# A change to a kernel

A Trainium2 kernel in raw Bass. Each change is traced through the code before it is run; then its result is given, and at the end why.

## The inputs

From the reference program:

~~~python
D_MODEL = 1024
BATCH = 1
SEQ = 256
DEPTH = 2
GRID_W = 64
N_MEM = 256
EPS = 1e-6
POOL_WIDTH = D_MODEL // 2
POOL_GROUPS = 4
POOL_GROUP_W = POOL_WIDTH // POOL_GROUPS
POOL_WINDOWS = (2, 4, 8, 16)
MLA_HEADS = 8
MLA_NOPE = 64
MLA_ROPE = 32
MLA_V = 64
MLA_QK = MLA_NOPE + MLA_ROPE
Q_LORA = D_MODEL // 4
KV_LORA = D_MODEL // 8
ROPE_THETA = 10000.0
Q_BLOCK = 128
W_IN_EVEN = POOL_WIDTH + Q_LORA + KV_LORA + MLA_ROPE
MIX_EVEN = POOL_WIDTH + MLA_HEADS * MLA_V
NA_HEADS = 16
NA_HEAD_DIM = 64
NA_KH = 8
NA_KW = 16
NA_WIDTH = NA_HEADS * NA_HEAD_DIM
MEM_HEADS = 4
MEM_HEAD_DIM = D_MODEL // MEM_HEADS
D_FF = 4 * D_MODEL
N_A = DEPTH // 2
N_B = DEPTH - N_A
D_FF_2 = 2816
D_RNN = 1280
N_GATE_BLOCKS = 5
GATE_BW = D_RNN // N_GATE_BLOCKS
CONV_WIDTH = 4
LRU_C = 8.0
N_HEADS = 16
HEAD_DIM = D_MODEL // N_HEADS
DILATION_PAIRS = ((128, 1), (512, 4), (2048, 16))
N_GROUPS = len(DILATION_PAIRS)
DEEPNORM_ALPHA = float((2 * DEPTH) ** 0.25)
LN_EPS = 1e-5
NEG_INF = -1e30
def setup_inputs(seed=0):
    out = dict(first_inputs(seed))
    for name, value in second_inputs(seed + 1).items():
        if name != "x":
            out[name + "_2"] = value
    return out
def setup_inputs(seed=0):
    import zlib
    import numpy as np
    out = dict(_drawn_inputs(seed))
    spreads = {}
    factors = {'mix_norm_g': 3.968,
     'xattn_norm_g': 8.0,
     'mem_q_g': 8.0,
     'mem_tok_norm_g': 8.0,
     'mem_k_g': 8.0,
     'pool_scale': 4.604,
     'q_lora_g': 8.0,
     'kv_lora_g': 8.0,
     'mla_q_g': 8.0,
     'mla_k_g': 8.0,
     'na_q_g': 8.0,
     'na_k_g': 8.0,
     'na_rpb': 5.233,
     'rg_conv_b_2': 5.529,
     'rg_gate_b_2': 45.699}
    for name, (base, spread) in spreads.items():
        noise = np.random.default_rng([zlib.crc32(name.encode()), seed]).standard_normal(out[name].shape)
        drawn = base * np.exp(spread * noise) if base else spread * noise
        out[name] = __import__('jax').numpy.asarray(drawn.astype(out[name].dtype))
    for name, factor in factors.items():
        out[name] = (out[name] * factor).astype(out[name].dtype)
    return out
~~~

## The kernel

This version passes the check below. Parts that the changes do not touch are left out, as marked.

~~~python
from contextlib import ExitStack
import numpy as np
import concourse.bass as bass
from concourse import mybir
F32 = mybir.dt.float32
F32R = mybir.dt.float32r
ALU = mybir.AluOpType
ACT = mybir.ActivationFunctionType
AX = mybir.AxisListType
P = 128
S = 256
D = 1024
# ... lines 13 to 21 left out
EPS, LN_EPS = 1e-6, 1e-5
FC = 2816 // P
RC = 1280 // P
DILATIONS = (1, 4, 16)
REACH = 128
HEADS = 16
PAIRS = HEADS // 2
ALPHA = float(4 ** 0.25)
FIRST_MEAN = 4
RECENTRED_BY_DVE = (1, 1, 1, 1, 1, 3)
GELU_A, GELU_B = float(np.sqrt(2 / np.pi) * 0.044715), 1 / 0.044715
NEG = -1e30
RING = 4
SLOT = 11 * P
TRI = 3 * P
NA_COLS = 32 + NA_KW // 2
NA_KEYS = GRID_H * NA_COLS
NA_FROM = (0, GRID_W - NA_COLS)
STREAM = [("mem_k", 8, 1024, 8), ("mem_v", 8, 1024, 4), ("in_t", 4, 1024, 4), ("in_pool", 4, 1024, 2),
          ("uq", 2, 768, 4), ("ukv", 1, 1024, 4), ("out_e", 8, 1024, 8)]
for _l in (0, 1):
    if _l == 1:
        STREAM += [("na_q", 8, 1024, 8), ("na_k", 8, 1024, 8), ("na_v", 8, 1024, 4), ("out_o", 8, 1024, 8)]
    STREAM += [(f"mq{_l}", 8, 1024, 8), (f"mo{_l}", 8, 1024, 8)]
    for _h in (0, 1):
        STREAM += [(f"ff1_{_l}{_h}", 16, 1024, 16), (f"ff2_{_l}{_h}", 16, 1024, 8)]
for _l in (0, 1):
    for _f in (0, 1):
        if (_l, _f) == (1, 0):
            STREAM += [("kv_k", 8, 1024, 8), ("kv_v", 4, 1024, 2)]
        if (_l, _f) == (0, 1):
            STREAM += [("rg", 25, 1024, 20), ("rg_out", 8, 1280, 8)]
        if (_l, _f) == (1, 1):
            STREAM += [("kv_v2", 4, 1024, 2), ("dq", 24, 1024, 24), ("do", 8, 1024, 8)]
        STREAM += [(f"fi{_l}{_f}", 2 * FC, 1024, 2 * FC), (f"fo{_l}{_f}", 16, 1408, 8)]
def starts(table, col=1):
    at, out = 0, {}
    for row in table:
# ... lines 60 to 68 stand in the diff
UNITS = {row[0]: row[1] for row in STREAM}
CHUNKS = {row[0]: row[3] for row in STREAM}
WIDTH = [row[2] for row in STREAM for _ in range(row[1])]
TOTAL = len(WIDTH)
RMS = ["mt", "mix0", "xa0", "ff0", "mix1", "xa1", "ff1"]
INPUTS = RMS + ["b2", "ln0", "ln1", "ln2", "ln3", "ln4"]
IN0 = {name: DC * n for n, name in enumerate(INPUTS)}
ACT0 = starts([("lat", 3), ("pool", 4), ("mla", 4), ("mem0", 4), ("ff1_00", 16), ("ff1_01", 16), ("na", 8),
               ("mem1", 4), ("ff1_10", 16), ("ff1_11", 16), ("fi00", FC), ("conv", RC), ("lru", RC // 2),
               ("fi01", FC), ("fi10", FC), ("dil", 8), ("fi11", FC)])
NORM0 = starts([("mem_k", 4), ("lat", 1)])
VEC0 = starts([("mq0", 8), ("na", 16), ("mq1", 8)])
ONCE = {"mq0": 1, "na": 2, "mq1": 3}
PAIR0 = {"na": 0}
HEAD0 = starts([("mla", 8), ("mem0", 4), ("na", 16), ("mem1", 4), ("dil", 16)])
PROBS0 = starts([("mla", 8), ("mem0", 4), ("mem1", 4)])
HALF0 = starts([("ff1_00", 16), ("ff1_01", 16), ("ff1_10", 16), ("ff1_11", 16), ("fi00", 2 * FC), ("fi01", 2 * FC),
                ("fi10", 2 * FC), ("dq", 24), ("fi11", 2 * FC)])
NA_BANK = (4, 5, 0, 1)
NA_TURN_BANK = (6, 3)
NA_OUT_BANK = (7, 2)
LN_ACC = [ACC0[name] for name in ("fo00", "rg_out", "fo01", "fo10", "do", "fo11")]
PCOL = starts(PARAMS := [
    ("mix0", 8), ("mix1", 8), ("xa0", 8), ("xa1", 8), ("ff0", 8), ("ff1", 8), ("mt", 8), ("mq0", 2),
    ("mq1", 2), ("mk", 2), ("cq", 2), ("ckv", 1), ("ps", 4), ("mlaq", 1), ("mlak", 1), ("naq", 1),
    ("nak", 1), ("lng", 48), ("lnb", 48), ("cw", 40), ("cb", 10), ("gb", 20), ("lam", 10), ("poolw", 512)])
NPARAM = sum(n for _, n in PARAMS)
CCOL = starts(CONSTS := [("ident", 128), ("ones", 128), ("pick2", 30), ("pick1", 15), ("rot", 96), ("namask", 64),
                         ("cos", 256), ("sin", 256)])
NCONST = sum(n for _, n in CONSTS)
class Pos:
    def __init__(self, base, i=0, per=0):
        self.base, self.i, self.per = base, i, per
    def __call__(self, k=0):
        if isinstance(self.i, int):
            return self.base + k + self.i * self.per
        return self.i * self.per + (self.base + k)
    def shift(self, k):
# ... lines 107 to 126 left out
def build(nc, dram, out):
    ctx = ExitStack()
    with ctx:
# ... lines 130 to 142 left out
        act_hi, act_lo = act_both[:, :, 0, :], act_both[:, :, 1, :]
        big = sb("big", [P, 40, S])
# ... lines 145 to 152 left out
        ones = con[:, CCOL["ones"]:CCOL["ones"] + P]
# ... lines 154 to 280 left out
        act_hi_ready = sem("act_hi_ready")
        act_ready = sem("act_ready")
# ... lines 283 to 335 left out
        conv_done = sem("conv_done")
# ... lines 337 to 368 left out
        def rg_bank(i):
            return i if 4 <= i < 8 else (RC + i) % 4
        block_ = ctx.enter_context(nc.Block())
        @block_.sync
        def _(sp):
# ... lines 374 to 386 left out
            for name, n, width, _ in STREAM:
                size = 4 if n % 4 == 0 and name != "dq" else n
                for k, i in turns(sp, n, size, first=1):
                    for j in range(size):
# ... lines 391 to 395 left out
                        if name == "rg":
                            kind, nth = RG_ORDER[k + j]
                            source = dram["rg_" + kind][nth, :, :]
# ... lines 399 to 435 left out
        def _(pe):
# ... lines 437 to 546 left out
            def from_act(name, count=lambda k: k + 1):
                return lambda k: (act_ready, ACT0[name] + count(k))
# ... lines 549 to 570 left out
            def stats(name):
# ... lines 572 to 577 left out
                nc.tensor.matmul(pt[:, 4, 0:S], ones, summed[:, 0, :], start=True, stop=True).then_inc(stat_ready, 1)
# ... lines 579 to 583 left out
            def vec_sum_of(name, c):
                pe.wait_ge(vec_sq, VEC0[name] + c + 1)
                sq = y[:, c % 8, :]
                if c < 8:
                    h, heads = ((2 * c, con[:, CCOL["pick2"] + 14:CCOL["pick2"] + 16]) if name == "na"
                                else (c // 2, ones[:, 0:1]))
# ... lines 590 to 616 left out
            def mem_k_sums(g):
# ... lines 618 to 620 left out
                for c in range(2):
                    mm = nc.tensor.matmul(pt[:, 6 + g % 2, 0:S], ones, y[:, 2 * (g % 2) + c, :],
                                          start=(c == 0), stop=(c == 1))
                mm.then_inc(hsum_ready, 1)
            def attend(name, heads, score, turn, value, first=None):
                h0 = HEAD0[name]
                for s in range(heads + 3):
# ... lines 628 to 639 left out
                    if s >= 3:
                        h = s - 3
                        pe.wait_ge(turned_copied, h0 + h + 1)
                        if h >= 2:
                            pe.wait_ge(act_ready, ACT0[name] + h - 1)
# ... lines 645 to 660 left out
            ins, acts = (in_hi, in_lo), (act_hi, act_lo)
# ... lines 662 to 674 left out
            def latent_sums():
                pe.wait_ge(hsq_ready, NORM0["lat"] + 1)
                nc.tensor.matmul(pt[:, 6, 0:S], ones, big[:, 8, :], start=True, stop=False)
                nc.tensor.matmul(pt[:, 6, 0:S], ones, big[:, 9, :], start=False, stop=True)
                nc.tensor.matmul(pt[:, 6, S:2 * S], ones, big[:, 10, :], start=True, stop=True
# ... lines 680 to 694 left out
            def queries(t):
                for n in range(2):
# ... lines 697 to 699 left out
                    for k in range(2):
                        w = slice(k * 384, k * 384 + 384)
                        nc.tensor.matmul(o, act_hi[:, 8 + k, ts], w_hi[:, u % RING, w], start=(k == 0), stop=False)
                        nc.tensor.matmul(o, act_lo[:, 8 + k, ts], w_hi[:, u % RING, w], start=False, stop=False)
                        mm = nc.tensor.matmul(o, act_hi[:, 8 + k, ts], w_lo[:, u % RING, w], start=False, stop=(k == 1))
                    mm.then_inc(uq_done, 1)
            pe.wait_ge(act_ready, ACT0["pool"])
# ... lines 707 to 709 left out
            for part in range(2):
# ... lines 711 to 713 left out
                for t in range(2):
                    o, ts = pt[:, 4 + 2 * part + t, :], slice(t * P, t * P + P)
                    nc.tensor.matmul(o, act_hi[:, 10, ts], w_hi[:, u % RING, w], start=True, stop=False)
                    nc.tensor.matmul(o, act_lo[:, 10, ts], w_hi[:, u % RING, w], start=False, stop=False)
                    nc.tensor.matmul(o, act_hi[:, 10, ts], w_lo[:, u % RING, w], start=False, stop=True
# ... lines 719 to 770 left out
            def mla_value(p):
                v = chunks(big, 20, 4)
                pe.wait_ge(turned_copied, h_mla + 2 * p + 2)
                pe.wait_ge(act_ready, ACT0["mla"] + max(p - 1, 0))
# ... lines 775 to 900 left out
            def na_value(p):
                v = chunks(big, 16, 8)
                pe.wait_ge(turned_copied, h_na + 2 * p + 2)
                pe.wait_ge(act_ready, ACT0["na"] + p - 1)
# ... lines 905 to 930 left out
            def column_sums(bank, src, start):
                for t in range(2):
                    mm = nc.tensor.matmul(pt[:, bank + t, 0:64], src[:, t * P:t * P + P], ones[:, 0:64],
                                          start=start, stop=not start)
                return mm
            def broadcast_columns(bank, cols):
                for t in range(2):
                    mm = nc.tensor.matmul(pt[:, bank, t * P:t * P + P], cols[:, t:t + 1].broadcast_to([P, P]), ident,
                                          start=True, stop=True)
                return mm
            def into_layer_norm(name, kc, wait_src, n, first_k=0, wide=2, begun=0, beside=None):
                def each(m):
                    if m.base == FIRST_MEAN - 1:
                        pe.wait_ge(first_sum, (FIRST_MEAN - 1) * (n + 1))
                        nc.tensor.matmul(pt[:, 4, 0:S], minus_mean if kc <= RC else ones, mean_sum, start=True, stop=True
                                         ).then_inc(mean_ready, 1)
                project(name, kc, acts, wait_src, each=each, first_k=first_k, follows=kc > 8,
                        shift=(minus_mean, mean_sum) if kc <= RC else None, wide=wide, begun=begun)
# ... lines 949 to 964 left out
                elif n < 5:
                    for _ in range(4):
                        nc.tensor.matmul(pt[:, 3, :], act_hi[:, 0, 0:P], act_both[:, 1].rearrange("p t s -> p (t s)"),
# ... lines 968 to 996 left out
            for n, (kind, i) in enumerate(RG_ORDER):
# ... lines 998 to 1001 left out
                if kind == "gate":
                    pe.wait_ge(act_ready, ACT0["conv"] + 2 * i + 2)
                    if i:
                        pe.wait_ge(gate_tanh, 4 * i)
                    for q in range(4):
                        for k in range(2):
                            w = slice((2 * q + k) * P, (2 * q + k) * P + P)
                            mm = three(pt[:, 4 + q, 0:S], w_hi[:, slot, w], w_lo[:, slot, w],
                                       act_hi[:, 2 * i + k, :], act_lo[:, 2 * i + k, :], k == 0, k == 1)
                else:
                    if kind == "y" and 4 <= i < 8:
                        pe.wait_ge(gate_tanh, 2 * RC)
                    else:
                        pe.wait_ge(acc_free, m0 + (i - 3 if kind == "u" else i + 7 if i < 4 else i + 3))
                    b = i % 4 if kind == "u" else rg_bank(i)
# ... lines 1017 to 1021 left out
            into_layer_norm("rg_out", RC, from_act("lru", lambda k: k // 2 + 1), 1, first_k=RC)
# ... lines 1023 to 1057 left out
            def dil_value(p):
# ... lines 1059 to 1068 left out
                for t in range(2):
                    for c in range(2):
                        inverse = dil_esum[(2 * p + c) % 8][:, t:t + 1].broadcast_to([P, 64])
# ... lines 1072 to 1127 left out
        def _(act):
# ... lines 1129 to 1133 left out
            def split(u):
# ... lines 1135 to 1140 left out
                nc.scalar.activation(w_hi[:, u.slot(), w], raw[:, u.slot(), w], ACT.Copy).then_inc(hi_split, 1)
# ... lines 1142 to 1153 left out
            def prepare(name, src):
                for k in range(DC):
                    nc.scalar.activation(in_hi[:, k, :], src[:, k, :], ACT.Copy,
                                         scale=gain(name, k)).then_inc(in_hi_ready, 1)
            def mem_high(n):
                act.wait_ge(mem_landed[n], 16)
                for k in (2 * n, 2 * n + 1):
                    nc.scalar.activation(in_hi[:, k, :], spare[:, k, :], ACT.Copy,
                                         scale=gain("mt", k)).then_inc(in_hi_ready, 1)
            def half_units(part):
                w = slice(512 * part, 512 * part + 512)
                for u in range(2):
                    act.wait_ge(raw_landed[u] if part else half_landed[u], 16)
                    nc.scalar.activation(w_hi[:, u, w], raw[:, u, w], ACT.Copy
# ... lines 1168 to 1171 left out
            def next_input(name):
                def go(m):
                    k = m.base
                    act.wait_ge(acc_free, ACC0[PRODUCER[name]] + k + 1)
                    nc.scalar.activation(in_hi[:, k, :], x[:, k, :], ACT.Copy,
# ... lines 1177 to 1214 left out
            def attend(name, heads, exps, width, out_of):
                h0 = HEAD0[name]
                for s in range(1, heads + 4):
# ... lines 1218 to 1223 left out
                    if s >= 4:
# ... lines 1225 to 1227 left out
                        nc.scalar.activation(hi, o, ACT.Copy).then_inc(act_hi_ready, 1)
                    if 2 <= s < heads + 2:
# ... lines 1230 to 1233 left out
                        nc.scalar.activation(probs_t(h)[:, 0:width], pt[:, 6, 0:width], ACT.Copy
# ... lines 1235 to 1249 left out
            def na_copy(h):
                act.wait_ge(probs_turned, HEAD0["na"] + h + 1)
                act.wait_ge(heads_out, HEAD0["na"] + h // 2 * 2)
                nc.scalar.activation(na_probs_t(h), pt[:, NA_TURN_BANK[h % 2], :], ACT.Copy).then_inc(turned_copied, 1)
            def na_high(p):
                act.wait_ge(heads_out, HEAD0["na"] + 2 * p + 2)
                nc.scalar.activation(grid_rows(act_hi[:, p, :]), na_out(p), ACT.Copy).then_inc(act_hi_ready, 1)
# ... lines 1257 to 1277 left out
            def dil_copy(h):
                act.wait_ge(probs_turned, HEAD0["dil"] + h + 1)
                act.wait_ge(heads_out, HEAD0["dil"] + h // 2)
                nc.scalar.activation(dil_probs_t(h), pt[:, 6, 0:TRI], ACT.Copy).then_inc(turned_copied, 1)
            def query_half(n):
                act.wait_ge(unit_used, UNIT0["dq"] + n + 1)
                nc.scalar.activation(big[:, query_chunk(n), :], pt[:, query_bank(n), S:2 * S], ACT.Copy
# ... lines 1285 to 1287 left out
            def dil_spread(p):
                act.wait_ge(heads_out, HEAD0["dil"] + p + 1)
                nc.scalar.activation(big[:, 8 + p, :], pt[:, 7, S:2 * S], ACT.Copy).then_inc(dil_wide, 1)
            def dil_high(p):
                act.wait_ge(dil_scaled, p + 1)
                nc.scalar.activation(act_hi[:, DC + p, :], big[:, p, :], ACT.Copy).then_inc(act_hi_ready, 1)
# ... lines 1294 to 1331 left out
            link(nc.scalar.activation(sp_s, gain("lam", 0, RC), ACT.Abs))
# ... lines 1333 to 1364 left out
            def latents(m):
# ... lines 1366 to 1371 left out
                if m.base == 1:
                    act.wait_ge(head_normed, n + 1)
                    for k in range(3):
                        nc.scalar.activation(act_hi[:, 8 + k, :], big[:, 8 + k, :], ACT.Copy
                                             ).then_inc(act_hi_ready, 1)
            units("in_pool", after=latents)
            def queries(t):
# ... lines 1379 to 1382 left out
                for n in range(2):
                    nc.scalar.activation(q_tok[:, t, 4 * n:4 * n + 4, :],
                                         pt[:, 2 * t + n, 0:384].rearrange("p (h d) -> p h d", h=4), ACT.Copy
# ... lines 1386 to 1403 left out
            nc.scalar.activation(pooled[:, 0:512], pt[:, 6, :], ACT.Copy)
            nc.scalar.activation(pooled[:, 512:1024], pt[:, 7, :], ACT.Copy).then_inc(pool_read, 1)
            def mla_query_dims(p):
                act.wait_ge(queries_turned, p + 1)
                nc.scalar.activation(chunks(big, 4 + 2 * p, 2)[0:MLA_QK], pt[0:MLA_QK, p, :], ACT.Copy,
                                     scale=gain("mlaq", rows=MLA_QK)).then_inc(query_dims, 1)
            def mla_key_dims(p):
                act.wait_ge(keys_turned, p + 1)
                nc.scalar.activation(chunks(big, 12 + 2 * p, 2)[0:MLA_QK], pt[0:MLA_QK, 4 + p % 2, :], ACT.Copy
# ... lines 1413 to 1422 left out
            def mla_copy(h):
                act.wait_ge(probs_turned, HEAD0["mla"] + h + 1)
                act.wait_ge(heads_out, HEAD0["mla"] + h // 2 * 2)
                nc.scalar.activation(mla_probs_t(h), pt[:, 4 + h % 2, :], ACT.Copy).then_inc(turned_copied, 1)
            def mla_high(p):
                act.wait_ge(heads_out, HEAD0["mla"] + 2 * p + 2)
                nc.scalar.activation(act_hi[:, 4 + p, :], mla_out(p), ACT.Copy).then_inc(act_hi_ready, 1)
# ... lines 1430 to 1432 left out
            for g in range(4):
                nc.scalar.activation(act_hi[:, g, :], pt[:, 6 + g // 2, (g % 2) * S:(g % 2) * S + S],
                                     ACT.Copy, scale=gain("ps", g)).then_inc(act_hi_ready, 1)
# ... lines 1436 to 1463 left out
            def out_mem(h):
                return pt[:, 7 - 2 * (h % 2), :].rearrange("p (n s) -> p n s", n=2), act_hi[:, 2 * h:2 * h + 2, :], act_lo[:, 2 * h:2 * h + 2, :]
            def queries_after(name, norm, gained=False):
                def go(m):
                    root_at(norm)(m)
                    for c in range(3) if m.base == 3 else [m.base - 1] if m.base > 3 else []:
                        act.wait_ge(acc_free, ACC0[name] + c + 1)
                        vec_square("na" if name == "na_q" else name, c, 0)
                        if gained:
                            act.wait_ge(vec_sq, VEC0[name] + c + 1)
                            nc.scalar.activation(big[:, c, :], big[:, c, :], ACT.Copy, scale=gain(name, c % 2)
# ... lines 1475 to 1482 left out
            def mlp(l):
                for h in range(2):
                    name = f"ff1_{l}{h}"
                    r0 = HALF0[name]
                    def relu_half(m):
                        if not isinstance(m.i, int) or m.base + r0 >= 2:
                            act.wait_ge(relu_ready, m.shift(r0)(-1))
                        nc.scalar.activation(act_c[m.base % 2], pt[:, m.base % 4, S:2 * S], ACT.Copy
                                             ).then_inc(half_copied, 1)
                    def relu_hi(m):
                        act.wait_ge(relu_ready, m.shift(r0)(1))
                        nc.scalar.activation(act_hi[:, m(), :], act_a[m.base % 2], ACT.Square
                                             ).then_inc(act_hi_ready, 1)
                        act.wait_ge(act_ready, m.shift(ACT0[name])(-1))
# ... lines 1497 to 1546 left out
            for t in range(2):
                nc.scalar.activation(chunks(big, 16, 8)[:, 1024 * t + 512:1024 * t + 1024], pt[:, 2 + t, :], ACT.Copy,
# ... lines 1549 to 1567 left out
            def layer_norm(n, held, last=False):
# ... lines 1569 to 1571 left out
                nc.scalar.activation(ln_rest_wide, pt[:, 7, 0:S], ACT.Copy).then_inc(rest_copied, 1)
                def shift(out, k):
                    return nc.scalar.activation(out[:, k, :], y[:, k, :], ACT.Identity, bias=gain("lnb", n * DC + k))
                for k in range(DC):
# ... lines 1576 to 1578 left out
                    else:
                        shift(act_hi if n == 3 else in_hi, k).then_inc(in_hi_ready, 1)
# ... lines 1581 to 1588 left out
            def swiglu(l, f, n):
                q0 = [(0, 0), (0, 1), (1, 0), (1, 1)].index((l, f)) * FC
                m0 = ACC0[f"fi{l}{f}"]
                a0 = ACT0[f"fi{l}{f}"]
                def half(m):
                    p = Pos(m.base // 2, m.i, m.per // 2)
                    if m.base % 2 == 1:
                        act.wait_ge(act_ready, p.shift(a0)(-1))
                    nc.scalar.activation((act_c if m.base % 2 else act_b)[p.base % 2], pt[:, m.base % 4, S:2 * S],
                                         ACT.Copy).then_inc(half_copied, 1)
                def after(m):
                    p = Pos(m.base // 2, m.i, m.per // 2)
                    if m.base % 2 == 0:
                        act.wait_ge(acc_free, m.shift(m0)(1))
                        nc.scalar.activation(act_a[p.base % 2], act_b[p.base % 2], ACT.Silu).then_inc(silu_ready, 1)
                    else:
                        act.wait_ge(up_ready, p.shift(q0)(1))
                        nc.scalar.activation(act_hi[:, p(), :], act_c[p.base % 2], ACT.Copy).then_inc(act_hi_ready, 1)
                units(f"fi{l}{f}", before=half, after=after)
                units(f"fo{l}{f}", upm=2, after=ln_squares(n), hold=True)
                layer_norm(n, UNIT0[f"fo{l}{f}"] + 15 + RING, last=(l, f) == (1, 1))
            swiglu(0, 0, 0)
            act.wait_ge(const_ready, 3)
            def gates(n):
                if n:
                    act.wait_ge(gate_exp, 2 * n)
                for q in range(2):
                    nc.scalar.activation(act_a[q], pt[:, 4 + q, 0:S], ACT.Tanh, scale=0.5,
                                         bias=halfb[:, 2 * n + q:2 * n + q + 1]).then_inc(gate_tanh, 1)
                for q in range(2):
                    c = 2 * n + q
                    if n:
                        act.wait_ge(gated_in, c - 1)
                    nc.scalar.activation(act_b[q], pt[:, 6 + q, 0:S], ACT.Tanh, scale=0.5,
                                         bias=halfb[:, RC + c:RC + c + 1]).then_inc(gate_tanh, 1)
            def decays(n):
                act.wait_ge(gate_tanh, 4 * n + 2)
                for q in range(2):
                    c = 2 * n + q
                    nc.scalar.activation(big[:, 20 + c, :], act_a[q], ACT.Tanh, scale=half_decay[:, c:c + 1],
                                         bias=half_decay[:, c:c + 1])
                    nc.scalar.activation(lru_a(n)[:, q * S:q * S + S], act_a[q], ACT.Exp, scale=minus_decay[:, c:c + 1],
                                         bias=minus_decay[:, c:c + 1]).then_inc(gate_exp, 1)
            def lru_hi(p):
# ... lines 1633 to 1641 stand in the diff
                    nc.scalar.activation(chunks(big, 20 + 2 * p, 2), chunks(big, 20 + 2 * p, 2), ACT.Sqrt
                                         ).then_inc(lru_root, 1)
            def gelu(k):
                act.wait_ge(acc_free, ACC0["rg"] + RC + k)
                nc.scalar.activation(big[:, RC + k, :], pt[:, rg_bank(k), 0:S], ACT.Gelu_apprx_tanh
# ... lines 1647 to 1656 stand in the diff
                                         scale=gain("cw", 3 * RC + i)).then_inc(conv0, 1)
                if kind == "gate":
                    gates(i)
                split(Pos(u + RING))
                if kind == "u" and i == 2:
                    nc.scalar.activation(warm, eps, ACT.Tanh)
                if kind == "gate":
                    decays(i)
                if kind == "y" and i in (0, 2):
                    lru_roots(*((0, RC // 2 - 1) if i == 0 else (RC // 2 - 1, RC // 2)))
# ... lines 1667 to 1674 stand in the diff
            units("kv_k")
            units("kv_v")
            swiglu(1, 0, 3)
            act.wait_ge(ln_root, 4)
            act.dma_start(chunks(spare, 0, 8)[:, 0:3 * TRI], dram["dist"]).then_inc(dist_landed, 16)
            for q in (2, 3):
                split(Pos(UNIT0["kv_v2"] + q + RING))
            dil_attend()
            units("do", after=ln_squares(4), hold=True)
            layer_norm(4, UNIT0["do"] + 7 + RING)
            swiglu(1, 1, 5)
        @block_.vector
        def _(dve):
            v = nc.vector
            links = [0]
            def link(ins):
                links[0] += 1
                ins.then_inc(dve_step, 1)
                dve.wait_ge(dve_step, links[0])
            def split(u):
                if u.base >= TOTAL:
                    return
                w = slice(0, WIDTH[u.base])
                dve.wait_ge(hi_split, u(1))
                v.tensor_tensor(w_lo[:, u.slot(), w], raw[:, u.slot(), w], w_hi[:, u.slot(), w].bitcast(F32),
                                ALU.subtract).then_inc(lo_split, 1)
            def units(name, upm=1, before=None, after=None, hold=False):
                n, u0 = UNITS[name], UNIT0[name]
                size = 4 * upm if n % 4 == 0 else n
                for k, i in turns(dve, n, size, last=1):
                    for j in range(size):
                        m = Pos((k + j) // upm, i, size // upm)
                        ends = j % upm == upm - 1
                        if before and ends:
                            dve.wait_ge(unit_used, Pos(u0 + k + j, i, size)(1))
                            before(m)
                        if not (hold and k + j == n - 1):
                            split(Pos(u0 + k + j + RING, i, size))
# ... lines 1713 to 1716 left out
            def input_low(name, src):
                def go(m):
# ... lines 1719 to 1721 left out
                    if name != "b2":
                        e = v.scalar_tensor_tensor(out=in_lo[:, k, :], in0=src[:, k, :], scalar=gain(name, k),
                                                   in1=hi, op0=ALU.mult, op1=ALU.subtract)
                    else:
                        e = v.tensor_tensor(in_lo[:, k, :], src[:, k, :], hi, ALU.subtract)
# ... lines 1727 to 1797 left out
            def attend(name, heads, maxes, norms, out_of, first=None):
                h0 = HEAD0[name]
                for s in range(heads + 4):
# ... lines 1801 to 1810 left out
                    if s >= 4:
                        h = s - 4
                        dve.wait_ge(act_hi_ready, ACT0[name] + h + 1)
                        o, hi, lo = out_of(h)
                        v.tensor_tensor(lo, o, hi.bitcast(F32), ALU.subtract).then_inc(act_ready, 1)
# ... lines 1816 to 1846 left out
            def na_low(p):
                dve.wait_ge(act_hi_ready, ACT0["na"] + p + 1)
                v.tensor_tensor(grid_rows(act_lo[:, p, :]), na_out(p), grid_rows(act_hi[:, p, :]).bitcast(F32),
                                ALU.subtract).then_inc(act_ready, 1)
# ... lines 1851 to 1894 left out
            def dil_low(p):
                dve.wait_ge(act_hi_ready, ACT0["dil"] + p + 1)
                dve.wait_ge(dil_scaled, p + 1)
                v.tensor_tensor(act_lo[:, DC + p, :], big[:, p, :], act_hi[:, DC + p, :].bitcast(F32), ALU.subtract
                                ).then_inc(act_ready, 1)
# ... lines 1900 to 1953 left out
            def half_units(part):
                w = slice(512 * part, 512 * part + 512)
                for u in range(2):
                    dve.wait_ge(hi_split if part else half_high, u + 1)
                    v.tensor_tensor(w_lo[:, u, w], raw[:, u, w], w_hi[:, u, w].bitcast(F32), ALU.subtract
# ... lines 1959 to 1984 left out
            def decays():
                link(v.scalar_tensor_tensor(out=sp_q, in0=sp_q, scalar=1.0, in1=sp_s, op0=ALU.add, op1=ALU.mult))
                link(v.tensor_scalar(sp_t, gain("lam", 0, RC), -1.0, 0.0, ALU.mult, ALU.max))
# ... lines 1988 to 1992 left out
            def mem_k_after(m):
# ... lines 1994 to 1998 left out
                if m.base == 5:
                    dve.wait_ge(acc_free, ACC0["mem_k"] + 5)
                    v.tensor_tensor(big[:, 24:29, :], big[:, 24:29, :], rstd.unsqueeze(1).broadcast_to([P, 5, S]), ALU.mult)
# ... lines 2002 to 2036 left out
            def latents(q):
# ... lines 2038 to 2047 left out
                if q == 1:
                    for k in range(3):
                        dve.wait_ge(act_hi_ready, ACT0["lat"] + k + 1)
                        v.tensor_tensor(act_lo[:, 8 + k, :], big[:, 8 + k, :], act_hi[:, 8 + k, :].bitcast(F32),
                                        ALU.subtract).then_inc(act_ready, 1)
# ... lines 2053 to 2080 left out
            v.tensor_tensor(k_sums, k_sums, kr_sum.unsqueeze(2).broadcast_to([P, 2, MLA_HEADS]), ALU.add
# ... lines 2082 to 2085 left out
            def over_heads(table):
                return table.unsqueeze(2).broadcast_to([P, 2, MLA_HEADS, table.shape[2]])
# ... lines 2088 to 2093 left out
            for t in range(2):
                inverse = q_rstd[:, t, 8:16].rearrange("p (u h) -> p u h", u=2)
                v.tensor_tensor(k_tok(t)[:, :, :, 0:MLA_NOPE], pt[:, 4 + t, :].rearrange("p (u h d) -> p u h d", u=2, h=4),
                                inverse.unsqueeze(3).broadcast_to([P, 2, 4, MLA_NOPE]), ALU.mult).then_inc(acc_free, 1)
                ends = kr_turned[:, t, :].unsqueeze(1).unsqueeze(1).broadcast_to([P, 2, 4, MLA_ROPE])
                e = v.tensor_tensor(k_tok(t)[:, :, :, MLA_NOPE:MLA_QK], ends,
                                    inverse.unsqueeze(3).broadcast_to([P, 2, 4, MLA_ROPE]), ALU.mult)
# ... lines 2101 to 2116 left out
            def mla_low(p):
                dve.wait_ge(act_hi_ready, ACT0["mla"] + p + 1)
                v.tensor_tensor(act_lo[:, 4 + p, :], mla_out(p), act_hi[:, 4 + p, :].bitcast(F32), ALU.subtract
                                ).then_inc(act_ready, 1)
            def pool_low(g):
                dve.wait_ge(act_hi_ready, ACT0["pool"] + 2 + g // 2 * 2)
                v.scalar_tensor_tensor(out=act_lo[:, g, :], in0=pt[:, 6 + g // 2, (g % 2) * S:(g % 2) * S + S],
                                       scalar=gain("ps", g), in1=act_hi[:, g, :].bitcast(F32),
                                       op0=ALU.mult, op1=ALU.subtract).then_inc(act_ready, 1)
# ... lines 2126 to 2155 left out
            def out_mem(h):
                return pt[:, 7 - 2 * (h % 2), :].rearrange("p (n s) -> p n s", n=2), act_hi[:, 2 * h:2 * h + 2, :], act_lo[:, 2 * h:2 * h + 2, :]
# ... lines 2158 to 2279 left out
            def layer_norm(n, held, last=False):
# ... lines 2281 to 2285 left out
                v.scalar_tensor_tensor(out=ln_var, in0=pt[:, 4:6, 0], scalar=1.0 / D, in1=ln_restsq,
                                       op0=ALU.mult, op1=ALU.subtract).then_inc(var_done, 1)
                def recentre(k):
                    return v.tensor_tensor(y[:, k, :], y[:, k, :], ln_rest_wide, ALU.subtract)
# ... lines 2290 to 2297 left out
                for k in range(DC + behind):
# ... lines 2299 to 2303 left out
                    if k >= behind and not last:
                        hi, lo = (act_hi, act_lo) if n == 3 else (in_hi, in_lo)
                        c = k - behind
                        dve.wait_ge(in_hi_ready, IN0[f"ln{n}"] + c + 1)
                        v.scalar_tensor_tensor(out=lo[:, c, :], in0=y[:, c, :],
                                               scalar=gain("lnb", n * DC + c), in1=hi[:, c, :].bitcast(F32),
                                               op0=ALU.add, op1=ALU.subtract).then_inc(in_ready, 1)
# ... lines 2311 to 2314 left out
            def swiglu(l, f, n):
                name = f"fi{l}{f}"
                q0 = [(0, 0), (0, 1), (1, 0), (1, 1)].index((l, f)) * FC
                m0, a0 = ACC0[name], ACT0[name]
# ... lines 2319 to 2334 left out
            def conv(k):
                acc, u = pt[:, k % 4, 0:S], big[:, k, :]
                dve.wait_ge(conv0, k + 1)
                for s in (1, 2, 3):
                    e = v.scalar_tensor_tensor(out=u[:, s:S], in0=acc[:, 0:S - s],
                                               scalar=gain("cw", (3 - s) * RC + k), in1=u[:, s:S],
# ... lines 2341 to 2343 left out
                e.then_inc(conv_done, 1)
                dve.wait_ge(conv_done, k + 1)
                dve.sem_inc(acc_free, 1)
            def gated(n):
                for q in range(2):
                    c = 2 * n + q
                    dve.wait_ge(gate_tanh, 4 * n + 3 + q)
                    dve.wait_ge(act_ready, ACT0["conv"] + c + 1)
                    v.scalar_tensor_tensor(out=big[:, c, :], in0=act_b[q], scalar=1.0, in1=big[:, c, :],
                                           op0=ALU.add, op1=ALU.mult).then_inc(gated_in, 1)
            def one_plus_a(n):
                t = chunks(big, 2 * n, 2)
                dve.wait_ge(gate_exp, 2 * n + 2)
                dve.wait_ge(gated_in, 2 * n + 2)
                v.scalar_tensor_tensor(out=t, in0=lru_a(n), scalar=1.0, in1=t, op0=ALU.add, op1=ALU.mult
                                       ).then_inc(gated_wide, 1)
            def scan(p):
                st = chunks(big, 20 + 2 * p, 2)
                dve.wait_ge(lru_root, p + 1)
                dve.wait_ge(gated_wide, p + 1)
                if p == 1:
                    v.tensor_tensor(st, st, chunks(big, 2 * p, 2), ALU.mult)
                else:
                    dve.wait_ge(scan_input, (0, 2, 3, 4).index(p) + 1)
                link(v.memset(lru_a(p)[:, S:S + 1], 0.0))
                link(v.tensor_tensor_scan(chunks(big, 30 + 2 * p, 2), lru_a(p), chunks(big, 20 + 2 * p, 2), 0.0,
                                          ALU.mult, ALU.add))
            def lru_product(p):
                dve.wait_ge(acc_free, ACC0["rg"] + RC + 2 * p + 2)
                v.scalar_tensor_tensor(out=chunks(big, 2 * p, 2), in0=chunks(big, 30 + 2 * p, 2), scalar=0.5,
                                       in1=chunks(big, RC + 2 * p, 2), op0=ALU.mult, op1=ALU.mult
                                       ).then_inc(lru_out, 1)
            def lru_lo(p):
                dve.wait_ge(act_hi_ready, ACT0["lru"] + p + 1)
                v.tensor_tensor(act_lo[:, RC + 2 * p:RC + 2 * p + 2, :], big[:, 2 * p:2 * p + 2, :],
                                act_hi[:, RC + 2 * p:RC + 2 * p + 2, :].bitcast(F32), ALU.subtract).then_inc(act_ready, 1)
            for n, (kind, i) in enumerate(RG_ORDER):
                if kind == "u":
                    conv(i)
                if kind == "gate":
                    gated(i)
                split(Pos(UNIT0["rg"] + n + RING))
                if kind == "gate" and 0 < i < RC // 2 - 1:
                    one_plus_a(i - 1)
                if kind == "y" and i in (0, 2):
# ... lines 2389 to 2400 stand in the diff
            swiglu(0, 1, 2)
            def dil_keys(m):
                v.tensor_scalar(big[:, 24 + m.base, :], pt[:, m.base % 4, 0:S], k_steps, 0.125 * 2.0 ** m.base,
                                ALU.mult, ALU.mult).then_inc(acc_free, 1)
            units("kv_k", after=dil_keys)
            tokens("kv_v", chunks(big, 32, 8), 1024, scaled=False, bank0=4)
            swiglu(1, 0, 3)
            dil_attend()
            into_y_of_do = into_y_centred(4)
            for m in range(3):
                dve.wait_ge(unit_used, UNIT0["do"] + m + 1)
                into_y_of_do(Pos(m))
            split(Pos(UNIT0["do"] + RING))
            for m in range(3, DC):
                dve.wait_ge(unit_used, UNIT0["do"] + m + 1)
                into_y_of_do(Pos(m))
                for k in (1, 2) if m == 3 else (m - 1,):
                    split(Pos(UNIT0["do"] + k + RING))
            layer_norm(4, UNIT0["do"] + 7 + RING)
            swiglu(1, 1, 5)
        @block_.gpsimd
        def _(pool):
            g_ = nc.gpsimd
            def squares(name, src):
                n = RMS.index(name) - 1
                to = y if n else spare
                for k in range(DC):
                    if n:
                        pool.wait_ge(acc_free, ACC0[PRODUCER[name]] + k + 1)
                    g_.tensor_tensor(to[:, k, :], src[:, k, :], src[:, k, :], ALU.mult
                                     ).then_inc(sq_made if k else sq_ready, 1)
                    if k:
                        pool.wait_ge(sq_made, (DC - 1) * n + k)
                        pool.wait_ge(sq_ready, DC * n + k)
                        g_.tensor_tensor(to[:, 0, :], to[:, 0, :], to[:, k, :], ALU.add).then_inc(sq_ready, 1)
            for k in range(1, DC):
                pool.wait_ge(mem_squared, k + 1)
                if k > 1:
                    pool.wait_ge(mem_summed, k - 1)
                g_.tensor_tensor(y[:, 0, :], y[:, 0, :], y[:, k, :], ALU.add).then_inc(mem_summed, 1)
# ... lines 2441 to 2444 left out
            g_.tensor_copy(heads_wide.rearrange("p (h d) -> p h d", h=HEADS),
                           ident[0:HEADS, 0:HEADS].unsqueeze(2).broadcast_to([HEADS, HEADS, 64])
                           ).then_inc(heads_wide_ready, 1)
            def relu_square(l, h):
                name = f"ff1_{l}{h}"
                for k, i in turns(pool, 16, 4):
                    for j in range(4):
                        m = Pos(k + j, i, 4)
                        pool.wait_ge(relu_squared, m.shift(HALF0[name])(1))
                        g_.tensor_tensor(act_lo[:, m(), :], act_b[j % 2], act_hi[:, m(), :].bitcast(F32), ALU.subtract
                                         ).then_inc(act_ready, 1)
            def swiglu_lo(l, f):
                name = f"fi{l}{f}"
                for k, i in turns(pool, FC, 2):
                    for j in range(2):
                        m = Pos(k + j, i, 2)
                        pool.wait_ge(act_hi_ready, m.shift(ACT0[name])(1))
                        g_.tensor_tensor(act_lo[:, m(), :], act_c[j % 2], act_hi[:, m(), :].bitcast(F32),
                                         ALU.subtract).then_inc(act_ready, 1)
# ... lines 2464 to 2467 left out
            def na_norm(h):
                pool.wait_ge(na_inverse, h + 1)
                for t in range(2):
                    pr = na_window(h, t)
                    e = g_.tensor_scalar(pr, pr, na_esum[h % 4][:, t:t + 1], None, ALU.mult)
                e.then_inc(odd_normed, 1)
            pool.wait_ge(mask_landed, 64)
            for h in range(NA_HEADS):
# ... lines 2476 to 2478 left out
                if h == 3:
                    pool.wait_ge(vec_sum, VEC0["na"] + 16)
                    for n in range(4):
                        for t in range(2):
                            v = na_probs(n)[:, t * S:t * S + S].rearrange("p (r c) -> p r c", r=GRID_H)
                            e = g_.memset(v[:, :, NA_COLS:GRID_W] if t == 0 else v[:, :, 0:NA_FROM[1]], 0.0)
# ... lines 2485 to 2487 left out
                    pool.wait_ge(biased, h - 5)
                for t in range(2):
                    staged = na_stage[h % 4][:, t * S:t * S + S].rearrange("p (r c) -> p r c", r=GRID_H)
                    at, c0 = t * NA_KEYS, NA_FROM[t]
                    mask = na_mask[:, t * GRID_W + c0:t * GRID_W + c0 + NA_COLS]
                    e = g_.tensor_tensor(na_bias[h % 6][:, at:at + NA_KEYS].rearrange("p (r c) -> p r c", r=GRID_H),
                                         staged[:, :, c0:c0 + NA_COLS],
                                         mask.unsqueeze(1).broadcast_to([P, GRID_H, NA_COLS]), ALU.add)
                e.then_inc(bias_masked, 1)
            for h in range(NA_HEADS - 5, NA_HEADS, 2):
                na_norm(h)
            squares("xa1", x)
            squares("ff1", x)
            relu_square(1, 0)
            relu_square(1, 1)
            def norm_sums(n):
                for k in range(1, FIRST_MEAN):
                    pool.wait_ge(acc_free, LN_ACC[n] + k + 1)
                    if k > 1:
                        pool.wait_ge(first_sum, (FIRST_MEAN - 1) * n + k - 1)
                    g_.tensor_tensor(mean_sum, y[:, 0, :] if k == 1 else mean_sum, y[:, k, :], ALU.add
                                     ).then_inc(first_sum, 1)
                for k in range(1, DC - 1):
                    pool.wait_ge(lnsq_ready, DC * n + k + 1)
                    if k > 1:
                        pool.wait_ge(sq_sum, 6 * n + k - 1)
                    g_.tensor_tensor(spare[:, 0, :], spare[:, 0, :], spare[:, k, :], ALU.add).then_inc(sq_sum, 1)
                    if k in (4, 5):
                        if k == 5:
                            pool.wait_ge(rest_part, 2 * n + 1)
                        else:
                            pool.wait_ge(mean_ready, n + 1)
                        pool.wait_ge(acc_free, LN_ACC[n] + k + 2)
                        g_.tensor_tensor(rest_sum, y[:, 4, :] if k == 4 else rest_sum, y[:, k + 1, :], ALU.add
                                         ).then_inc(rest_part, 1)
                pool.wait_ge(rest_copied, n + 1)
                for k in range(RECENTRED_BY_DVE[n], DC):
                    g_.tensor_tensor(y[:, k, :], y[:, k, :], ln_rest_wide, ALU.subtract).then_inc(recentred, 1)
# ... lines 2526 to 2531 stand in the diff
            for k in range(RC):
                conv_lo(k)
            for p in (0, 2, 3, 4):
                st = chunks(big, 20 + 2 * p, 2)
# ... lines 2536 to 2541 stand in the diff
            swiglu_lo(1, 0)
            norm_sums(3)
            for h in range(HEADS):
                pool.wait_ge(exp_ready, HEAD0["dil"] + h + 1)
                if h >= 4:
                    pool.wait_ge(probs_turned, HEAD0["dil"] + h - 3)
                sv = dil_sums[h % 3]
                g_.tensor_tensor(dil_probs(h), sv[:, 0, :], sv[:, 1, :], ALU.add).then_inc(pool_step, 1)
                pool.wait_ge(pool_step, h + 1)
                g_.tensor_tensor(dil_probs(h), dil_probs(h), sv[:, 2, :], ALU.add).then_inc(group_sum, 1)
            norm_sums(4)
            swiglu_lo(1, 1)
            norm_sums(5)
PRODUCER = {"xa0": "out_e", "ff0": "mo0", "mix1": "ff2_01", "xa1": "out_o", "ff1": "mo1", "b2": "ff2_11"}
def feature_major(a):
    n, d = a.shape
    return np.ascontiguousarray(a.T.reshape(d // P, P, n).transpose(1, 0, 2).reshape(P, -1))
def stationary(w, units_per_chunk=1):
    k, m = w.shape
    u = units_per_chunk
    t = w.reshape(u, k // P // u, P, m // P, P).transpose(3, 0, 2, 1, 4)
    return np.ascontiguousarray(t.reshape(m // P * u, P, k // u))
def moving(w):
    m = w.shape[1]
    t = w.reshape(4, 2, P, m // 512, 512).transpose(3, 0, 2, 1, 4)
    return np.ascontiguousarray(t.reshape(m // 512 * 4, P, 1024))
def vectors(*parts):
    return np.concatenate([p.reshape(-1, P) for p in parts]).T
def constants():
    c = np.zeros((P, NCONST), np.float32)
    c[:, CCOL["ident"]:CCOL["ident"] + P] = np.eye(P)
    c[:, CCOL["ones"]:CCOL["ones"] + P] = 1
    c[:64, CCOL["pick2"] + 14] = 1
    c[64:, CCOL["pick2"] + 15] = 1
    c[:, CCOL["pick1"] + 7] = 1
    half = MLA_ROPE // 2
    for d in range(half):
        c[MLA_NOPE + half + d, CCOL["rot"] + MLA_NOPE + d] = -1
# ... lines 2580 to 2615 left out
def pack(i):
# ... lines 2617 to 2642 left out
    gate = i["rg_gate_w_2"][0].reshape(2, 5, 2, P, 2, P)
    w["rg_gate"] = np.ascontiguousarray(gate.transpose(1, 3, 0, 4, 2, 5).reshape(5, P, 1024))
# ... lines 2645 to 2660 left out
def kernel(**inputs):
# ... lines 2662 to 2665 left out
    dram = {name: nc.dram_tensor(f"in_{name}", a.shape, F32, kind="ExternalInput").ap()
            for name, a in arrays.items()}
    out = nc.dram_tensor("out_0", (P, DC, S), F32, kind="ExternalOutput").ap()
# ... lines 2669 to 2672 left out
~~~

## The check

Each version is built for the chip and then run in the instruction-level simulator with its race detector on. The run must end, and the outputs must be finite and agree with the reference within bounds. A version can fail by a data race, a semaphore race, a deadlock, NaN or inf, wrong values, a read of memory that it has not written, or a refusal by the build. The simulator fills memory that was never written with NaN and refuses most reads of bytes that still belong to an earlier tile.

## Change 1, to the kernel above

~~~diff
--- before.py
+++ after.py
@@ -60,9 +60,8 @@
         out[row[0]] = at
         at += row[col]
     return out
-RG_ORDER = [("u", _k) for _k in range(5)] + [("gate", 0), ("u", 5), ("gate", 1)]
-for _n in range(2, RC // 2 - 1):
-    RG_ORDER += [("u", 2 * _n + 2), ("u", 2 * _n + 3), ("gate", _n)]
+RG_ORDER = [("u", _k) for _k in range(5)]
+RG_ORDER += [("gate", 0), ("u", 5), ("u", 6), ("gate", 1), ("u", 7), ("u", 8), ("gate", 2), ("u", 9), ("gate", 3)]
 RG_ORDER += [("y", 0), ("y", 1), ("gate", RC // 2 - 1)] + [("y", _k) for _k in range(2, RC)]
 UNIT0 = starts(STREAM)
 ACC0 = starts(STREAM, 3)
@@ -1633,9 +1632,6 @@
                 act.wait_ge(lru_out, p + 1)
                 nc.scalar.activation(act_hi[:, RC + 2 * p:RC + 2 * p + 2, :], big[:, 2 * p:2 * p + 2, :], ACT.Copy
                                      ).then_inc(act_hi_ready, 1)
-            def conv_hi(k):
-                act.wait_ge(conv_done, k + 1)
-                nc.scalar.activation(act_hi[:, k, :], big[:, k, :], ACT.Copy).then_inc(act_hi_ready, 1)
             def lru_roots(first, last):
                 for p in range(first, last):
                     act.wait_ge(gate_exp, 2 * p + 2)
@@ -1647,10 +1643,6 @@
                                      ).then_inc(acc_free, 1)
             for n, (kind, i) in enumerate(RG_ORDER):
                 u = UNIT0["rg"] + n
-                if kind == "u" and i:
-                    conv_hi(i - 1)
-                if kind == "y" and i == 0:
-                    conv_hi(RC - 1)
                 act.wait_ge(unit_used, u + 1)
                 if kind == "u":
                     nc.scalar.activation(big[:, i, :], pt[:, i % 4, 0:S], ACT.Identity, bias=gain("cb", i),
@@ -1667,8 +1659,9 @@
                 if kind == "y" and i >= 3:
                     for k in {3: (0, 1), 4: (2, 3), 5: (4, 5)}.get(i, (i,)):
                         gelu(k)
-                if kind == "y" and i >= 5:
-                    lru_hi(i - 5)
+                if kind == "y" and i >= 6:
+                    lru_hi(i - 6)
+            lru_hi(RC // 2 - 1)
             units("rg_out", after=ln_squares(1), hold=True)
             layer_norm(1, UNIT0["rg_out"] + 7 + RING)
             swiglu(0, 1, 2)
@@ -2389,12 +2382,13 @@
                     one_plus_a(RC // 2 - 2 + i // 2)
                 if kind == "gate" and i == RC // 2 - 1:
                     scan(1)
+                if kind == "y" and i == 4:
+                    lru_product(0)
                 if kind == "y" and 1 <= i <= 4:
                     scan((0, 2, 3, 4)[i - 1])
-                if kind == "y" and 5 <= i <= 8:
-                    lru_lo(i - 5)
-                if kind == "y" and i in (4, 5, 6, 7, 9):
+                if kind == "y" and i in (5, 6, 7, 9):
                     lru_product((4, 5, 6, 7, 9).index(i))
+            dve.wait_ge(act_ready, ACT0["lru"] + RC // 2 - 1)
             lru_lo(RC // 2 - 1)
             units("rg_out", before=into_y_centred(1), hold=True)
             layer_norm(1, UNIT0["rg_out"] + 7 + RING)
@@ -2526,6 +2520,8 @@
             swiglu_lo(0, 0)
             norm_sums(0)
             def conv_lo(k):
+                pool.wait_ge(conv_done, k + 1)
+                g_.tensor_tensor(act_hi[:, k, :], big[:, k, :], ones[:, 0:1].broadcast_to([P, S]), ALU.mult).then_inc(act_hi_ready, 1)
                 pool.wait_ge(act_hi_ready, ACT0["conv"] + k + 1)
                 g_.tensor_tensor(act_lo[:, k, :], big[:, k, :], act_hi[:, k, :].bitcast(F32), ALU.subtract
                                  ).then_inc(act_ready, 1)
@@ -2536,6 +2532,10 @@
                 pool.wait_ge(lru_root, p + 1)
                 pool.wait_ge(gated_wide, p + 1)
                 g_.tensor_tensor(st, st, chunks(big, 2 * p, 2), ALU.mult).then_inc(scan_input, 1)
+            for p in range(RC // 2 - 1):
+                pool.wait_ge(act_hi_ready, ACT0["lru"] + p + 1)
+                g_.tensor_tensor(act_lo[:, RC + 2 * p:RC + 2 * p + 2, :], big[:, 2 * p:2 * p + 2, :],
+                                 act_hi[:, RC + 2 * p:RC + 2 * p + 2, :].bitcast(F32), ALU.subtract).then_inc(act_ready, 1)
             norm_sums(1)
             swiglu_lo(0, 1)
             norm_sums(2)
~~~

### Trace

1. The hunks, in order.
   - `RG_ORDER`: the "u" and "gate" units are reordered. This touches raw/w_hi/w_lo slots and PSUM banks 0-7.
   - ACT `conv_hi` is deleted: the writer of `act_hi[:, 0..9]`, its `conv_done` wait and its `act_hi_ready` increments.
   - Its two calls in the ACT loop are deleted.
   - `lru_hi` moves from y5..y9 to y6..y9, plus one call after the loop.
   - DVE: `lru_product(0)` now comes before `scan(4)` at y4. `lru_lo(0..3)` is dropped, and an `act_ready` wait precedes `lru_lo(4)`.
   - Pool `conv_lo` gains a `conv_done` wait and a multiply by `ones` into `act_hi`, with an `act_hi_ready` increment.
   - Pool gains a loop of four lo subtractions that increment `act_ready`.

2. Length and membership of the order. The old list is u0-u4, gate0, u5, gate1, u6, u7, gate2, u8, u9, gate3: 14 units. The new one is u0-u4, gate0, u5, u6, gate1, u7, u8, gate2, u9, gate3: also 14. The tail (y0, y1, gate4, y2..y9) makes 25, matching `("rg", 25, 1024, 20)`. The DMA side indexes the same list by `RG_ORDER[k + j]`, and the slots go by n, so each engine still agrees on which unit sits in which slot.

3. Do the gates find their inputs? PE waits `act_ready, ACT0["conv"] + 2 * i + 2`. gate1 needs u0-u3 and comes after u6; gate2 needs up to u5 and comes after u8; gate3 needs up to u7 and comes after u9; gate4 needs u9. Every producing u precedes its gate. Gate-bank reuse goes by `pe.wait_ge(gate_tanh, 4 * i)`, and the gates still run 0 to 4.

4. Banks for u and y. u_i uses bank i%4 and waits `acc_free` at i-3, which is conv(i-4) released. u6 needs three convs, now one unit earlier; convs do not depend on gate1, so no cycle appears. y0 lands in bank (10+0)%4 = 2 and waits count 7, so conv(6) has left bank 2. y8 is in bank 2 and waits 11, the gelu of y0. y4-y7 wait `gate_tanh` 20, which is after all the gate reads. These close.

5. Pool as writer of `act_hi[:, k, :]`. The new wait is `pool.wait_ge(conv_done, k + 1)`; the DVE increment is `e.then_inc(conv_done, 1)` on the last tap of conv(k). The bytes of `big[:, k, :]` are therefore final. Could fo00 matmuls still read the old `act_hi` chunks? conv(k) waits `conv0`, ACT's increment after `act.wait_ge(unit_used, u + 1)`, so PE has finished u_k. The Trainium skill's TensorE page says that matmuls complete in program order, so fo00 is done.

6. Within `conv_lo`, the hi multiply increments `act_hi_ready` and the next line waits `ACT0["conv"] + k + 1` before reading `act_hi`. The Trainium skill's GPSIMD page warns that consecutive Pool instructions are not a barrier between cores; here there is a semaphore wait, and the partitions match as well. After it, `act_ready` rises, and DVE `gated` waits `ACT0["conv"] + c + 1` before overwriting `big[:, c, :]`. Both Pool reads of that chunk are over by then.

7. Is the new operand legal and written? `big` and `act_hi` are in SBUF, so Pool touches no PSUM. `ones` is a slice of `con`, which Pool already reads as `ident`. The passing matmul `ones, big[:, 8, :]`, with `big` used as plain F32 in DVE subtractions, suggests F32 for `ones`. PE used `ones` for the preceding layer norm, so these bytes landed before conv_done can rise. A stride-0 in1 is the form of the mask add. Multiplying by 1.0 keeps the value, and the store goes to the same tile dtype that ACT wrote. Does Pool round on that store as ACT did? Pool already writes `act_lo`, a matmul operand too. The declaration lies in left-out lines, so a small precision doubt remains; lo is computed from whatever hi was stored, so hi + lo stays consistent.

8. Semaphore order of `act_hi_ready`, now with two incrementing engines. Before conv, ACT increments for fi00, and Pool has waited for each in `swiglu_lo(0, 0)` before reaching `conv_lo(0)`. After conv, ACT's next increment is `lru_hi(0)` at y6. ACT has by then passed unit_used of gate4, which PE ran only after `act_ready` at conv+10. All ten Pool increments precede it. No wait can be met by the wrong increment.

9. Does removing `conv_hi` drop an order that ACT needed? ACT's next use of bank i%4 is after PE's refill, guarded by unit_used and PE's `acc_free`. `gelu(0)` waits `acc_free` at RC, meaning all ten convs. `gates` writes act_b after `gated_in, c - 1`: for n=1, q=0 that is 1, the read of act_b[0] by gated(0). Nothing leaned on `conv_done`.

10. DVE y units. y1: scan(0); gate4: scan(1); y2: scan(2); y3: scan(3); y4: product(0), then scan(4). Product(0) waits `acc_free` RC+2, the gelus 0 and 1, which ACT runs at y3. It reads chunks 30-31, written by scan(0) and awaited by `link`. It overwrites chunks 0-1, whose Pool reader is the multiply that scan(0) awaited through `scan_input` 1. At y5, `(4, 5, 6, 7, 9).index(5)` = 1, so the numbering holds: products 1, 2, 3, 4 at y5, y6, y7, y9. Product(3) needs gelu 7, ACT's y7; product(4) needs gelu 9, ACT's y9.

11. Deadlock test on `lru_hi`. ACT y6 waits `lru_out` 1 (DVE y4), y7 waits 2 (y5), y8 waits 3 (y6), y9 waits 4 (y7). Before `lru_hi(0)` blocks, ACT has issued gelu 6 and the split of its unit. DVE y4 also needs scan(4): `lru_root` 5 is ACT's y2, and `scan_input` 4 is Pool's after `gated_wide` 5 from DVE's y2. Final `lru_hi(4)` follows gelu(9), which product(4) needs. Every edge points backward in unit number.

12. Pool's added loop. It follows the `scan_input` multiplies, all needed before scan(4), so it blocks none of them. For p=0 it waits `ACT0["lru"] + 1`, for p=3 `+ 4`. ACT's copy waited `lru_out`, so Pool's read of `big[2p]` is ordered after DVE through ACT. The destination `act_lo[:, 10..17]` was last read by fo00. No printed line rewrites `big[0:8]` before rg_out consumes these results.

13. `act_ready` in the lru range: Pool gives 1-4 in order, DVE waits `ACT0["lru"] + RC // 2 - 1` = +4, then `lru_lo(4)` gives +5. PE's `k // 2 + 1` waits therefore name the right pair. `norm_sums(1)` starts after Pool's four subtractions, which need only ACT's y9 work. Totals remain 10 and 5, so later bases hold.

14. Weighing. The riskiest new access is Pool writing `act_hi` in place of ACT, closed by `pool.wait_ge(conv_done, k + 1)` together with the following `act_hi_ready` wait. The reorder and the handover of `act_ready` close by count. What remains is the rounding or acceptance of the Pool store in the tile's dtype, which the printed code supports. The forecast is that the version passes.

Verdict before the run: it passes the check (chance of passing: 88 in 100).

### Result

The version passed the check. It also gave the right result on a Trainium2 chip.

## Why change 1 passed

A near version was refused by the build:

~~~text
AssertionError: tensor_tensor on nc.gpsimd: max with in0 dt.float32, in1 dt.float32 and out dt.float32r has no Pool-engine datapath: with a floating-point out the Pool engine runs only pow, or add, subtract and mult on floating-point inputs (neuron-cc: NCC_IBIR766 "the Pool engine only supports pow/add/subtract/mult for float TensorTensor", or NCC_IXCG966 / NCC_IXCG083 when in0 is a 32- or 64-bit integer); use nc.vector.tensor_tensor
  line 2669, in kernel: build(nc, dram, out)
  line 2415, in build: @block_.gpsimd
  line 2529, in _: conv_lo(k)
  line 2524, in conv_lo: g_.tensor_tensor(act_hi[:, k, :], big[:, k, :], big[:, k, :], ALU.max).then_inc(act_hi_ready, 1)
~~~

From that version to this one:

~~~diff
--- before.py
+++ after.py
@@ -2522,5 +2522,5 @@
             def conv_lo(k):
                 pool.wait_ge(conv_done, k + 1)
-                g_.tensor_tensor(act_hi[:, k, :], big[:, k, :], big[:, k, :], ALU.max).then_inc(act_hi_ready, 1)
+                g_.tensor_tensor(act_hi[:, k, :], big[:, k, :], ones[:, 0:1].broadcast_to([P, S]), ALU.mult).then_inc(act_hi_ready, 1)
                 pool.wait_ge(act_hi_ready, ACT0["conv"] + k + 1)
                 g_.tensor_tensor(act_lo[:, k, :], big[:, k, :], act_hi[:, k, :].bitcast(F32), ALU.subtract
~~~

The place most exposed to a fault is the new Pool write of `act_hi[:, k, :]`, which replaces ACT's deleted Copy. Two things keep it right.

Legality: the line multiplies by `ones[:, 0:1].broadcast_to([P, S])` with `ALU.mult`. The near version differs only there, taking `ALU.max` of `big[:, k, :]` with itself. Its build stopped in `conv_lo` because, in a `tensor_tensor` with a floating-point out, Pool runs only `pow`, or `add`, `subtract` and `mult` on floating-point inputs. Both forms leave the value unchanged before the store, but only `mult` has a Pool datapath. That rule comes from the message. The message also names the dtypes: float32 input, float32r output.

Order, from the code: `pool.wait_ge(conv_done, k + 1)` holds the multiply until DVE's last tap of `conv(k)`. `pool.wait_ge(act_hi_ready, ACT0["conv"] + k + 1)` holds the subtraction until the multiply completes. The Trainium skill's GPSIMD page asks for such a wait where another core's partitions are read; here, with the same partitions, the second wait is still what orders the subtraction after the multiply. The version without either wait was not run.

For the moved LRU work, Pool gives `act_ready` 1 to 4, and DVE waits for `ACT0["lru"] + RC // 2 - 1` before its fifth.

The trace in hindsight. Steps 5 to 8 decided it: the order of the Pool write, its operands and its semaphore counts. Step 7 asked about memory, dtype and broadcast, yet never tested the ALU operation on Pool, which is where the near version failed.

Step 11 is false in "Every edge points backward in unit number": product(3) at DVE's y7 waits for gelu 7 at ACT's y7, and product(4) at y9 for gelu 9 at y9. No cycle follows, since `gelu` precedes the `lru_hi` wait in ACT's unit.

Step 7 rested on left-out declarations for the dtypes; the message confirms float32r for `act_hi` and float32 for `big`. The passes settle the doubt about the store's acceptance and precision within the check.

To carry over. When an elementwise identity with a floating-point output is moved from ScalarE to a Pool `tensor_tensor`, check that the ALU operation itself is one Pool runs (`add`, `subtract`, `mult` or `pow` by the message), as well as the waits that hand the buffer over.
